# Hybrid block: attention and matrix-memory branches, gated projections, partly Strassen matmuls

A Trainium2 kernel in Tile, and a series of changes to it. Each change is traced through the code, then its result is given.

The first phase normalizes and modulates the input into `hTh` and `hTl`, a high and a low part whose three cross products give the precise matmuls. The second phase walks `NG` steps: each step splits the weights of step `g + A` with `A` = 4, multiplies those of step `g`, and calls the hooks that `at` registered for it. Weights stream through six `raw` slots, split weights through five `wh` and `wl` slots, results through two `mm` slots and four `aux` slots in PSUM. Large intermediates share the single-slot tags `s0` to `s6` and `bias`, so a tile enters only after the last read of the tile before it. Chunks named in `STRASSEN` take 14 steps, form seven block products and need sums of weight blocks and of `hT` quadrants beforehand.

## The inputs

The reference program's inputs, by name, type and shape:

~~~text
x: float32 [1, 256, 1024]
c: float32 [1, 1024]
w_ada: float32 [1, 1024, 3072]
b_ada: float32 [1, 3072]
norm_w: float32 [1, 1024]
w_in: float32 [1, 1024, 11272]
q_norm_w: float32 [1, 128]
k_norm_w: float32 [1, 128]
rel_bias: float32 [32, 8]
conv_w: float32 [1, 4, 2048]
conv_b: float32 [1, 2048]
b_igate: float32 [1, 4]
b_fgate: float32 [1, 4]
ml_norm_w: float32 [1, 1024]
w_att_proj: float32 [1, 1024, 1024]
w_ml_proj: float32 [1, 1024, 1024]
w_out: float32 [1, 1024, 1024]
~~~

## The kernel

This version passes the check below. Parts that the changes do not touch are left out, as marked.

~~~python
import math
from contextlib import ExitStack
import concourse.bass as bass
import concourse.tile as tile
from concourse import mybir
from concourse._compat import with_exitstack
from concourse.masks import make_identity
F32 = mybir.dt.float32
F32R = mybir.dt.float32r
AF = mybir.ActivationFunctionType
OP = mybir.AluOpType
AX = mybir.AxisListType
D = 1024
S = 256
KT = 8
AH, AD = 8, 128
MH, MD = 4, 256
EPS = 1e-6
NEG = -1e30
BUCKETS = 32
RING, WS_AT = 1152, 80
COL = dict(qa=0, ka=1024, va=2048, za=3072, qm=4096, km=5120, vm=6144, zm=7168, om=8192,
           ig=9216, fg=9220, ga=9224, gm=10248)
D_IN = 11272
P_NW, P_SH, P_SC, P_GT, NPRM = 0, 8, 16, 24, 32
# ... lines 26 to 31 left out
WARM = 1
KX = 248
NR = 1536 + KX + 8
def rel_bucket_starts():
    first, ratio = BUCKETS // 2, math.log(128 / (BUCKETS // 2))
    out = []
    for dist in range(S):
        if dist < first:
            out.append(dist)
        else:
            out.append(min(first + int(math.log(dist / first) / ratio * (BUCKETS - first) + 1e-9),
                           BUCKETS - 1))
    return out
@with_exitstack
def tile_hybrid(ctx: ExitStack, tc: tile.TileContext, x, c, params, params2, rel_t, w_row, ada_mod, ada_gate,
                w_in, w_att_proj, w_ml_proj, w_out, out):
    nc = tc.nc
    PS = bass.MemoryType.PSUM
# ... lines 50 to 55 left out
    consts = ctx.enter_context(tc.tile_pool(name="consts", bufs=1))
    rawp = ctx.enter_context(tc.tile_pool(name="rawp", bufs=6))
    dram = ctx.enter_context(tc.tile_pool(name="dram", bufs=1, space=bass.MemoryType.DRAM))
    ctx.enter_context(tc.manual_schedule())
    ident = consts.tile([128, 128], F32, name="ident")
    ones = consts.tile([128, 128], F32, name="ones")
    prm = consts.tile([128, NPRM], F32, name="prm")
    prm2 = consts.tile([128, NPRM2], F32, name="prm2")
    relT = consts.tile([AH, BUCKETS], F32, name="relT")
    rvec = consts.tile([AH, 384], F32, name="rvec")
    hTh = consts.tile([128, KT, S], F32R, name="hTh")
    hTl = consts.tile([128, KT, S], F32R, name="hTl")
    Ab = consts.tile([128, KT], F32, name="Ab")
    Bb = consts.tile([128, KT], F32, name="Bb")
    b1 = consts.tile([128, KT], F32, name="b1")
    mhalf = consts.tile([128, 16], F32, name="mhalf")
    qns = consts.tile([128, 1], F32, name="qns")
    ssx = consts.tile([128, 2], F32, name="ssx")
    rsx = consts.tile([128, 2], F32, name="rsx")
    rvd = dram.tile([32, AH, 384], F32, name="rvd")
    bgt = prm2[:36, P_G:P_G + 1]
    p1 = ExitStack()
    ph = p1.enter_context(tc.tile_pool(name="ph1", bufs=1, reuse_waits="tile"))
    pp = p1.enter_context(tc.tile_pool(name="ps1", bufs=1, space=PS))
    xt = ph.tile([128, 2, D], F32, name="xt")
    xnT = ph.tile([128, KT, S], F32, name="xnT")
# ... lines 82 to 92 left out
    def load_ada(k):
        t = ph.tile([128, 2, D], F32, name="adat", bufs=4)
        for s in (1, 0):
            nc.sync.dma_start(t[:, s], ada_mod[k, s])
        adat[k] = t
    def load_row(k):
        t = rawp.tile([128, 2048], F32, name="raw")
        for c0, c1 in ((0, 512), (512, NR)) if k < 4 else ((0, NR),):
            nc.sync.dma_start(t[:, c0:c1], w_row[k, :, c0:c1])
        wrow[k] = t
    def modulation(k):
        kc = slice(k, k + 1)
        for s, m, b, r in ((1, prm[:, P_NW + k:P_NW + k + 1], b1[:, kc], Ab), (0, 1.0, prm[:, P_SH + k:P_SH + k + 1], Bb)):
            nc.vector.tensor_tensor_reduce(sq[:, 1], adat[k][:, s], cb, m, b, OP.mult, OP.add, r[:, kc])
    sums = {}
    def modulation_sum(k, s):
        if s:
            sums[k] = ph.tile([128, 2], F32, name="sums", bufs=2)
        nc.vector.tensor_tensor_reduce(sq[:, 1], adat[k][:, s], cb, 1.0, 0.0, OP.mult, OP.add, sums[k][:, s:s + 1])
    def modulation_scale(k):
        kc = slice(k, k + 1)
        nc.scalar.activation(Ab[:, kc], sums[k][:, 1:2], AF.Identity, scale=prm[:, P_NW + k:P_NW + k + 1], bias=b1[:, kc])
    def modulation_shift(k):
        kc = slice(k, k + 1)
        nc.scalar.activation(Bb[:, kc], sums[k][:, 0:1], AF.Identity, bias=prm[:, P_SH + k:P_SH + k + 1])
    def modulate(k, parts="ij"):
        kc = slice(k, k + 1)
        if "i" in parts:
            nc.scalar.activation(hTh[:, k], xnT[:, k], AF.Identity, scale=Ab[:, kc], bias=Bb[:, kc])
        if "j" not in parts:
            return
        hf[k] = ph.tile([128, S], F32, name="hf", bufs=2)
        nc.scalar.activation(hf[k], xnT[:, k], AF.Identity, scale=Ab[:, kc], bias=Bb[:, kc])
    def modulate_low(k):
        nc.vector.tensor_tensor(hTl[:, k], hf[k], hTh[:, k].bitcast(F32), op=OP.subtract)
    def split_hi(k, c0, c1, copy=nc.scalar.copy):
        if k not in wsp:
            wsp[k] = (ph.tile([128, NR], F32R, name="wrh", bufs=3), ph.tile([128, NR], F32R, name="wrl", bufs=3))
        copy(wsp[k][0][:, c0:c1], wrow[k][:, c0:c1])
    def split_low(k, e, c0, c1):
        h, l = wsp[k]
        cs = slice(c0, c1)
        e.tensor_tensor(l[:, cs], wrow[k][:, cs], h[:, cs].bitcast(F32), op=OP.subtract)
    def mm_row(k, ch, passes=(0, 1, 2)):
        h, l = wsp[k]
        n = 512 if ch < 3 else NR - 1536
        cs = slice(ch * 512, ch * 512 + n)
        ops = ((hTh, h), (hTl, h), (hTh, l)) if ch else ((hTh, h), (hTh, l), (hTl, h))
        for i in passes:
            a, b = ops[i]
            for t in range(2):
                nc.tensor.matmul(pm[ch][:, t], a[:, k, t * 128:(t + 1) * 128], b[:, cs],
                                 start=k == 0 and i == 0 and (ch < 3 or t == 0),
                                 stop=k == KT - 1 and i == 2 and (ch < 3 or t == 1), skip_group_check=ch == 3)
    lp = [0]
    def next_loads(n):
        while n and lp[0] < len(P1_LOADS):
            (load_ada if P1_LOADS[lp[0]][0] == "A" else load_row)(int(P1_LOADS[lp[0]][1]))
            lp[0] += 1
            n -= 1
    next_loads(4)
    diag = ph.tile([128, 2, 128], F32, name="diag")
    sq = ph.tile([128, 2, D], F32, name="sq")
    cb = ph.tile([128, D], F32, name="cb")
    pp.tile([128, 512], F32, name="aux1")
    pp.tile([128, 1024], F32, name="pm1")
    pp.tile([128, 512], F32, name="pg")
    pw = pp.tile([128, 2, 512], F32, name="warm", tag="pm0")
    def keep_clock(n):
        for _ in range(n):
            nc.tensor.matmul(pw[:, 0, 0:128], ident, ident, start=True, stop=True)
    keep_clock(WARM)
    pc = [pp.tile([128, 512], F32, name="pc0", tag="pg"), pp.tile([128, D], F32, name="pc1", tag="pm2")]
    for n in range(2):
        nc.tensor.matmul(pc[n][:, 0:512], ones[0:1, :], crow[:, n * 512:(n + 1) * 512], start=True, stop=True)
    def root(t):
        nc.gpsimd.tensor_tensor(rsx[:, t:t + 1], ssx[:, t:t + 1], mhalf[:, 0:1], op=OP.pow)
# ... lines 170 to 180 left out
    def x_transposes(kp):
        pa = pp.tile([128, 2, 256], F32, name="xps", tag=("pm1", "aux1", "pg", "aux1")[kp])
        for t in range(2):
            for kk in range(2):
                k = 2 * kp + kk
                o, v = pa[:, kk, t * 128:(t + 1) * 128], xt[:, t, k * 128:(k + 1) * 128]
                nc.tensor.matmul(o, v, diag[:, t], start=t == 0 and kk == 0, stop=t == 1 and kk == 1,
                                 skip_group_check=True)
        xps[kp] = pa
    def x_copy(kp):
        nc.scalar.copy(xnT[:, 2 * kp:2 * kp + 2, :], xps[kp])
    pm = [None, None, None, None]
    def open_banks(last):
        if last:
            pm[3] = pp.tile([128, 2, NR - 1536], F32, name="pg")
        for i in () if last else (0, 1, 2):
            pm[i] = pp.tile([128, 2, 512], F32, name=f"pm{i}", tag=f"pm{i}")
    def some(*what):
        return lambda k: [mm_row(k, ch, (i,)) for ch, i in what]
    def rel_prep(part):
        bk = rel_bucket_starts()
        for b in range(8 * part, 8 * part + 8):
            ds_ = [d for d in range(S) if bk[d] == b]
            m0, m1 = 255 - max(ds_), 255 - min(ds_) + 1
            nc.gpsimd.tensor_copy(rvec[:, m0:m1], relT[:, b:b + 1].to_broadcast([AH, m1 - m0]))
    def late_params():
        nc.sync.dma_start(prm2, params2)
    def q_scale():
        nc.vector.tensor_scalar(qns, prm2[:, P_QN:P_QN + 1], AD ** -0.5, None, op0=OP.mult)
    def rel_write():
        nc.sync.dma_start(rvd.rearrange("b h m -> h b m"), rvec[:, None, :].to_broadcast([AH, 32, 384]))
    for step in P1_STEPS:
        op, k = step[0], int(step[1])
        if op == "L":
            next_loads(k)
        else:
            dict(C=modulation, H=modulate, R=rel_prep, K=keep_clock, T=x_transposes, t=x_copy, B=open_banks,
                 w=lambda k: split_hi(k, 0, 512), x=lambda k: split_hi(k, 512, 1024), y=lambda k: split_hi(k, 1024, NR),
                 U=lambda k: split_low(k, nc.vector, 0, 512), z=lambda k: split_low(k, nc.vector, 512, 1024),
                 v=lambda k: split_low(k, nc.vector, 1024, NR), G=modulate_low,
                 c=lambda k: modulation_sum(k, 1), k=lambda k: modulation_sum(k, 0),
                 a=modulation_scale, b=modulation_shift, i=lambda k: modulate(k, "i"), j=lambda k: modulate(k, "j"),
                 P=lambda k: mm_row(k, 0), Q=lambda k: mm_row(k, 1, (0, 1)), q=lambda k: mm_row(k, 1, (2,)),
                 N=lambda k: mm_row(k, 2), M=lambda k: mm_row(k, 3),
                 n=some((2, 0), (2, 1), (3, 0), (3, 1)), m=some((2, 2), (3, 2)),
                 e=some((0, 0), (0, 1), (0, 2), (1, 0), (1, 1), (1, 2), (2, 0), (2, 1), (3, 0), (3, 1), (2, 2), (3, 2))
                 )[op](k)
    chunks = []
    STRASSEN = ('zm', 'om')
    def seg(kind, src, c0, name, stat=None):
        if name in STRASSEN:
            chunks.append(dict(kind="str", src=src, c0=c0, half=0, n=512, name=name, stat=stat))
            return
        for hf in range(2):
            chunks.append(dict(kind=kind, src=src, c0=c0, half=hf, n=512, name=name, stat=stat))
    chunks.append(dict(kind="tok", src=win, c0=COL["ka"] + KX, half=1, n=512 - KX, name="ka", stat=None))
    seg("tok", win, COL["va"], "va")
    seg("ws", win, COL["za"], "za")
    seg("ws", win, COL["qm"], "qm")
    seg("ws", win, COL["km"], "km")
    seg("ws", watt, 0, "att", "ya")
    seg("tok", win, COL["zm"], "zm")
    seg("tok", win, COL["vm"], "vm")
    seg("tok", win, COL["om"], "om")
    seg("ws", win, COL["ga"], "ga")
    seg("ws", win, COL["gm"], "gm")
    seg("ws", wml, 0, "ml", "ym")
    seg("tok", wout, 0, "out", "y")
    NCH = len(chunks)
    C, step0, owner = {}, [], []
    for i, ch in enumerate(chunks):
        C[ch["name"], ch["half"]] = i
        step0.append(len(owner))
        owner.extend([i] * (14 if ch["kind"] == "str" else 4))
    NG = len(owner)
    for nm in STRASSEN:
        C[nm, 1] = C[nm, 0]
    def start(name, half=0):
        return step0[C[name, half]]
    def done(name, half):
        return step0[C[name, half]] + (14 if name in STRASSEN else 4)
    loads = []
    raw_of = {}
    last_use = {}
    def add_load(fn):
        loads.append(fn)
        return len(loads) - 1
    def raw_tile():
        return rawp.tile([128, 2048], F32, name="raw")
    rawt = {}
    def mk_single(c0, n, q):
        def f():
            t = raw_tile()
            v = t.rearrange("p (k n) -> p k n", k=4)
            nc.sync.dma_start(v[:, :, 0:n], win[:, 4 * q:4 * q + 4, c0:c0 + n])
            return v
        return f
    def mk_pair(src, c0, kp):
        def f():
            t = raw_tile()
            v = t.rearrange("p (k n) -> p k n", k=2)
            nc.sync.dma_start(v, src[:, 2 * kp:2 * kp + 2, c0:c0 + 1024])
            return v
        return f
    def mk_quarter(src, c0, r, h):
        def f():
            v = raw_tile().rearrange("p (k n) -> p k n", k=4)
            nc.sync.dma_start(v, src[:, 4 * r:4 * r + 4, c0 + 512 * h:c0 + 512 * h + 512])
            return v
        return f
    NSINGLE = 3
    GSEG = ("gm", "gm", "ml", "ml")
    gate_loads = []
    blocks = {}
    for i, ch in enumerate(chunks):
        if i < NSINGLE:
            for q in range(2):
                li = add_load(mk_single(ch["c0"] + 512 * ch["half"], ch["n"], q))
                for g in (2 * q, 2 * q + 1):
                    raw_of[step0[i] + g] = (li, slice(2 * (g % 2), 2 * (g % 2) + 2), slice(0, ch["n"]))
                last_use[li] = step0[i] + 2 * q + 1
        elif ch["kind"] == "str":
            for r, h, last in ((0, 0, 7), (0, 1, 3), (1, 1, 13), (1, 0, 11)):
                blocks[ch["name"], r, h] = li = add_load(mk_quarter(ch["src"], ch["c0"], r, h))
                last_use[li] = step0[i] + last
        elif ch["half"] == 0:
            for _ in range(GSEG.count(ch["name"])):
                gate_loads.append(add_load(mk_pair(ada_gate, 0, len(gate_loads))))
            for kp in range(4):
                li = add_load(mk_pair(ch["src"], ch["c0"], kp))
                for hf in range(2):
                    raw_of[step0[i + hf] + kp] = (li, slice(0, 2), slice(hf * 512, hf * 512 + 512))
                last_use[li] = step0[i + 1] + kp
    xload = add_load(lambda: None)
    issued = [0]
    def issue(n):
        while issued[0] < min(n, len(loads) - 1):
            rawt[issued[0]] = loads[issued[0]]()
            issued[0] += 1
# ... lines 320 to 325 left out
    hl = ctx.enter_context(tc.tile_pool(name="hl", bufs=1, reuse_waits="tile"))
    ps = ctx.enter_context(tc.tile_pool(name="ps", bufs=1, space=PS, reuse_waits="tile"))
    SL = {}
    FREE = {'s2': 112, 's1': 96, 's4': 48}
    def free(tag):
        if tag in FREE:
            hl.tile([128, FREE.pop(tag)], F32, name="free_" + tag, bufs=1)
    def slot(tag, shape, dt, name):
        free(tag)
        return hl.tile(shape, dt, name=name, tag=tag, bufs=1)
    def aux(shape):
        return ps.tile(shape, F32, name="aux", bufs=4)
    whl = {}
    HB = 5
    pool_lo = set()
    for nm in ("qm", "km"):
        for hf in range(2):
            pool_lo.update((done(nm, hf) + 3, done(nm, hf) + 4))
    def split(g, between=()):
        ch = chunks[owner[g]]
        if ch["kind"] == "str":
            j = g - step0[owner[g]]
            w = form(ch["name"], j // 2)[:, 2 * (j % 2):2 * (j % 2) + 2]
        else:
            li, ks, cs = raw_of[g]
            w = rawt[li][:, ks, cs]
        n = ch["n"]
        at0 = WS_AT if ch["kind"] == "ws" else 0
        h = hl.tile([128, RING], F32R, name="wh", bufs=HB)[:, at0:at0 + 1024].rearrange("p (k n) -> p k n", k=2)[:, :, 0:n]
        l = hl.tile([128, RING], F32R, name="wl", bufs=HB)[:, at0:at0 + 1024].rearrange("p (k n) -> p k n", k=2)[:, :, 0:n]
        nc.scalar.copy(h, w)
        for fn, a in between:
            fn(*a)
        e = nc.gpsimd if g in pool_lo else nc.vector
        e.tensor_tensor(l, w, h.bitcast(F32), op=OP.subtract)
        whl[g] = (h, l)
    hooks, hooks_between = {}, {}
    def at(step, fn, *a):
        hooks.setdefault(step, []).append((fn, a))
    def between(step, fn, *a):
        hooks_between.setdefault(step, []).append((fn, a))
    T = {}
    def block(name, r, h):
        return rawt[blocks[name, r, h]]
    def form(name, p):
        if p == 4:
            return T["t1", name]
        return block(name, *((0, 0), (0, 1), (1, 0), (0, 0), None, (1, 0), (1, 1))[p])
    def sum_forms(name, which, u):
        src, c0 = chunks[C[name, 0]]["src"], chunks[C[name, 0]]["c0"]
        def dram(r, h):
            return src[:, 4 * r:4 * r + 4, c0 + 512 * h:c0 + 512 * h + 512]
        if which == 0:
            T["t1", name] = slot("bias", [128, 4, 512], F32, "t1")
            nc.sync.dma_start(T["t1", name], dram(0, 0))
            return
        o, i = {1: (lambda: T["t1", name], lambda: dram(0, 1)), 3: (lambda: block(name, 0, 1), lambda: dram(1, 1)),
                2: (lambda: block(name, 0, 0), lambda: block(name, 0, 1)),
                4: (lambda: block(name, 1, 0), lambda: block(name, 0, 0))}[which]
        nc.gpsimd.dma_start(o(), i(), accum_op=OP.add)
    def left_sums():
        Sh = hl.tile([128, 48 + 4 * 512], F32R, name="Sh")[:, 48:].rearrange("p (s k m) -> p s k m", s=4, k=4)
        Sl = hl.tile([128, 4 * 512], F32R, name="Sl").rearrange("p (s k m) -> p s k m", s=4, k=4)
        r = slot("bias", [128, 4, 4, 128], F32, "lsum")
        q = [(slice(4 * (i % 2), 4 * (i % 2) + 4), slice(128 * (i // 2), 128 * (i // 2) + 128)) for i in range(4)]
        for i in range(4):
            nc.gpsimd.tensor_tensor(r[:, i], hTh[:, q[i][0], q[i][1]].bitcast(F32), hTl[:, q[i][0], q[i][1]].bitcast(F32),
                                    op=OP.add)
        nc.gpsimd.tensor_tensor(r[:, 3], r[:, 2], r[:, 3], op=OP.subtract)
        nc.gpsimd.tensor_tensor(r[:, 2], r[:, 0], r[:, 2], op=OP.subtract)
        nc.gpsimd.tensor_tensor(r[:, 0], r[:, 3], r[:, 0], op=OP.subtract)
        nc.gpsimd.tensor_tensor(r[:, 1], r[:, 1], r[:, 0], op=OP.add)
        T["Sh"], T["Sl"], T["lsum"] = Sh, Sl, r
    def left_split(i):
        nc.scalar.copy(T["Sh"][:, i], T["lsum"][:, i])
        nc.gpsimd.tensor_tensor(T["Sl"][:, i], T["lsum"][:, i], T["Sh"][:, i].bitcast(F32), op=OP.subtract)
    def left(p, k):
        i = (None, 2, None, 0, 3, None, 1)[p]
        if i is not None:
            return T["Sh"][:, i, k], T["Sl"][:, i, k]
        k, t = ((k, 0), None, (4 + k, 0), None, None, (4 + k, 1))[p]
        return hTh[:, k, t * 128:(t + 1) * 128], hTl[:, k, t * 128:(t + 1) * 128]
    def str_evac(ci, p):
        ch, (ba, bb) = chunks[ci], mmt[ci]
        put = PIECE[ch["name"]]
        if p == 0:
            T["pa"] = hl.tile([128, 2, 512], F32, name="pa", tag="scr", bufs=2)
            nc.scalar.copy(T["pa"][:, 0], ba[:, 0])
        elif p == 1:
            nc.vector.tensor_tensor(T["pa"][:, 1], ba[:, 1], T["pa"][:, 0], op=OP.add)
        elif p == 2:
            put(ba[:, 0], 0, 0)
        elif p == 3:
            T["pu"] = hl.tile([128, 2, 512], F32, name="pu", tag="scr", bufs=2)
            for i in (1, 0):
                nc.vector.tensor_tensor(T["pu"][:, i], bb[:, 1], T["pa"][:, i], op=OP.add)
        elif p == 4:
            nc.vector.tensor_tensor(T["pu"][:, 1], bb[:, 0], T["pu"][:, 1], op=OP.subtract)
# ... lines 424 to 430 left out
    def put_zm(v, t, h):
        if "zm" not in T:
            T["zm"] = slot("s1", [128, 2, D], F32, "zmt")
        nc.scalar.activation(T["zm"][:, t, h * 512:h * 512 + 512], v, AF.Silu)
    def put_om(v, t, h):
        if "om" not in T:
            T["om"] = slot("s2", [128, 2, D], F32, "omt")
        nc.scalar.activation(T["om"][:, t, h * 512:h * 512 + 512], v, AF.Sigmoid)
    def put_vm(v, t, h):
        if "vm" not in T:
            T["vm"] = slot("s0", [128, 2, MH, MD + 2], F32R, "vaug")
            T["vml"] = slot("s6", [128, 2, MH, MD], F32R, "vml")
            nc.gpsimd.tensor_copy(T["vm"][:, :, :, MD:MD + 2],
                                  ones[:, 0:16].rearrange("p (t h n) -> p t h n", t=2, h=MH))
        v, hs = v.rearrange("p (h d) -> p h d", d=MD), slice(2 * h, 2 * h + 2)
        nc.scalar.copy(T["vm"][:, t, hs, 0:MD], v)
        nc.vector.tensor_tensor(T["vml"][:, t, hs], v, T["vm"][:, t, hs, 0:MD].bitcast(F32), op=OP.subtract)
    PIECE = dict(zm=put_zm, om=put_om, vm=put_vm)
    def qk_evac(ps_t, which, half, c0=0, n=512):
        if which + "t" not in T:
            T[which + "t"] = slot("s0" if which == "q" else "s1", [128, 2, 2, 512], F32, which + "t")
            T[which + "T"] = slot("s2" if which == "q" else "s3", [128, AH, S], F32, which + "T")
        nc.scalar.copy(T[which + "t"][:, half, :, c0:c0 + n], ps_t[:, :, 0:n])
    def qk_ms(which, half):
        sqt = hl.tile([128, 2, 512], F32, name="sqt", tag="scr", bufs=2)
        nc.scalar.activation(sqt, T[which + "t"][:, half], AF.Square)
        ms = hl.tile([128, 8], F32, name="ms", bufs=4)
        nc.vector.tensor_reduce(ms, sqt.rearrange("p t (h d) -> p (t h) d", d=AD), axis=AX.X, op=OP.add)
        nc.gpsimd.tensor_scalar(ms, ms, 1.0 / AD, EPS, op0=OP.mult, op1=OP.add)
        nc.gpsimd.tensor_tensor(ms, ms, mhalf[:, 0:8], op=OP.pow)
        T["ms", which, half] = ms
    def qk_norm(which, half):
        v = T[which + "t"][:, half].rearrange("p t (h d) -> p (t h) d", d=AD)
        nc.vector.tensor_tensor(v, v, T["ms", which, half].unsqueeze(2).to_broadcast([128, 8, AD]), op=OP.mult)
    def qk_T(which, half):
        tok, dst = T[which + "t"], T[which + "T"]
        sc = qns if which == "q" else prm2[:, P_KN:P_KN + 1]
        for h0 in (4 * half, 4 * half + 2):
            pa = aux([128, 2, 256])
            for hh in range(2):
                for t in range(2):
                    nc.tensor.transpose(pa[:, hh, t * 128:(t + 1) * 128],
                                        tok[:, half, t, (h0 % 4 + hh) * 128:(h0 % 4 + hh + 1) * 128], ident)
            nc.scalar.activation(dst[:, h0:h0 + 2, :], pa, AF.Copy, scale=sc)
    def bias_read():
        L = 384
        Tb = slot("bias", [128, AH, S], F32, "Tb")
        for a in range(4):
            src = bass.AP(tensor=rvd.tensor, offset=rvd.offset + 127 - 32 * a,
                          ap=[[AH * L - 1, 32], [L, AH], [1, S]])
            nc.sync.dma_start(Tb[32 * a:32 * a + 32], src)
        T["Tb"] = Tb
    f = slice(32, 36)
    def gates_evac():
        gt = hl.tile([128, 2, 2, 32], F32, name="gt")
        nc.gpsimd.memset(gt, 0.0)
        nc.scalar.copy(gt[:, :, :, 0:4], pm[3][:, :, KX:KX + 8].rearrange("p t (g h) -> p t g h", g=2))
        T["gt"] = gt.rearrange("p t g h -> p t (g h)")
    def gates_0():
        G = slot("s6", [36, 8, S], F32, "G")
        T["G"] = G
        pa = aux([36, S])
        for t in range(2):
            nc.tensor.transpose(pa[:, t * 128:(t + 1) * 128], T["gt"][:, t, 0:36], ident)
        nc.scalar.activation(G[f, 0], pa[f], AF.Identity, bias=bgt[f])
        nc.scalar.activation(G[0:4, 0], pa[0:4], AF.Identity, bias=bgt[0:4])
    def gates_1():
        G = T["G"]
        nc.scalar.activation(G[f, 1], G[f, 0], AF.Abs)
        nc.scalar.activation(G[f, 1], G[f, 1], AF.Exp, scale=-1.0)
        nc.gpsimd.memset(G[0:4, 2], 0.0)
        nc.gpsimd.tensor_scalar(G[f, 2], G[f, 1], 1.0, None, op0=OP.add)
        nc.gpsimd.tensor_scalar(G[f, 4], G[f, 2], -1.0, None, op0=OP.add)
        nc.gpsimd.tensor_tensor(G[f, 4], G[f, 4], G[f, 1], op=OP.subtract)
        nc.gpsimd.tensor_scalar(G[f, 5], G[f, 0], 0.0, None, op0=OP.min)
    def gates_2():
        G = T["G"]
        nc.scalar.activation(G[f, 3], G[f, 2], AF.Ln)
    def gates_3():
        G = T["G"]
        nc.scalar.activation(G[f, 2], G[f, 3], AF.Exp, scale=-1.0)
        nc.gpsimd.tensor_tensor(G[f, 4], G[f, 4], G[f, 2], op=OP.mult)
        nc.gpsimd.tensor_tensor(G[f, 3], G[f, 3], G[f, 4], op=OP.subtract)
        nc.gpsimd.tensor_tensor(G[f, 5], G[f, 5], G[f, 3], op=OP.subtract)
    def gates_copy():
        G = T["G"]
        nc.scalar.copy(G[0:4, 1], G[f, 5])
    def gates_4():
        G = T["G"]
        nc.vector.tensor_tensor_scan(G[0:4, 3], G[0:4, 1], G[0:4, 2], 0.0, op0=OP.add, op1=OP.add)
        GE = hl.tile([36, S], F32, name="GE")
        T["GE"] = GE
        nc.gpsimd.memset(GE, 0.0)
        nc.vector.tensor_tensor(GE[0:4], G[0:4, 0], G[0:4, 3], op=OP.subtract)
        nc.vector.tensor_tensor_scan(G[0:4, 4], GE[0:4], GE[0:4], 0.0, op0=OP.max, op1=OP.max)
    def gates_5():
        G = T["G"]
        nc.vector.tensor_scalar(G[0:4, 5], G[0:4, 4], -1.0, None, op0=OP.mult)
        nc.vector.tensor_tensor(G[0:4, 6], G[0:4, 3], G[0:4, 4], op=OP.add)
        nc.scalar.activation(T["GE"][32:36], G[0:4, 6], AF.Exp, scale=-1.0)
        T["md"] = dram.tile([4, S], F32, name="md")
        nc.sync.dma_start(T["md"], G[0:4, 5])
    def gates_6():
        NM = hl.tile([128, MH, 384], F32, name="NM")
        T["NM"] = NM
        md = T["md"]
        nc.sync.dma_start(NM[:, :, 0:S], bass.AP(tensor=md.tensor, offset=md.offset,
                                                 ap=[[0, 128], [S, MH], [1, S]]))
    def gates_7():
        NM = T["NM"]
        nc.gpsimd.tensor_copy(NM[:, :, 256:384], NM[:, :, 128:256])
        for c0 in (0, 256):
            nc.gpsimd.affine_select(NM[:, :, c0:c0 + 128], NM[:, :, c0:c0 + 128], pattern=[[0, MH], [1, 128]],
                                    compare_op=OP.is_ge, fill=NEG, base=0, channel_multiplier=-1)
    def gates_T():
        pa = aux([128, 2, 64])
        for t in range(2):
            nc.tensor.transpose(pa[:, t, 0:36], T["GE"][:, t * 128:(t + 1) * 128], ident[:36, :36])
        gc = hl.tile([128, 2, 36], F32, name="gc")
        nc.vector.tensor_copy(gc, pa[:, :, 0:36])
        T["gc"] = gc
    def gates_D():
        DT = T["NM"]
        for h in range(MH):
            nc.scalar.activation(DT[:, h, 0:256], DT[:, h, 0:256], AF.Exp, bias=T["gc"][:, 0, h:h + 1])
            nc.scalar.activation(DT[:, h, 256:384], DT[:, h, 256:384], AF.Exp, bias=T["gc"][:, 1, h:h + 1])
    def att_qk(h):
# ... lines 558 to 563 left out
        P = hl.tile([128, 384], F32, name="P", bufs=3)
        st = hl.tile([128, 4], F32, name="st", bufs=3)
# ... lines 566 to 570 left out
    def att_exp(h):
        P, st = T["P", h]
        nc.scalar.activation(P[:, 0:256], P[:, 0:256], AF.Exp, scale=-1.0, bias=st[:, 0:1], accum_out=st[:, 2:3])
        nc.scalar.activation(P[:, 256:384], P[:, 256:384], AF.Exp, scale=-1.0, bias=st[:, 1:2],
                             accum_out=st[:, 3:4])
    def att_norm(h):
        P, st = T["P", h]
        nc.vector.reciprocal(st[:, 2:4], st[:, 2:4])
        nc.vector.tensor_scalar(P[:, 0:256], P[:, 0:256], st[:, 2:3], None, op0=OP.mult)
        nc.vector.tensor_scalar(P[:, 256:384], P[:, 256:384], st[:, 3:4], None, op0=OP.mult)
    def att_PT(h):
        P = T["P", h][0]
        pa = aux([128, 384])
        nc.tensor.transpose(pa[:, 0:128], P[:, 256:384], ident)
        nc.tensor.transpose(pa[:, 128:256], P[:, 0:128], ident)
        nc.tensor.transpose(pa[:, 256:384], P[:, 128:256], ident)
        nc.scalar.copy(T["PT"][:, h], pa)
    def att_av(h0):
# ... lines 589 to 599 left out
        yf = hl.tile([128, 2, 256], F32, name="yf", tag="scr", bufs=2)
# ... lines 601 to 604 left out
    def ev_va(pt, half):
        if half == 0:
            T["va"] = slot("s4", [128, 2, D], F32, "vat")
        nc.scalar.copy(T["va"][:, :, half * 512:half * 512 + 512], pt)
    def ev_za(pt, half):
        if half == 0:
            T["za"] = slot("s0", [128, AH, S], F32, "zat")
        nc.scalar.activation(T["za"][:, 4 * half:4 * half + 4], pt, AF.Silu)
    def conv(pt, half, nm, q):
        if nm not in T:
            T[nm] = slot("s3" if nm == "qm" else "s0", [128, KT, S], F32, nm + "T")
        base = (0 if nm == "qm" else 8) + 4 * half
        ii = (2 * q, 2 * q + 1)
        def col(r):
            return prm2[:, r:r + 1]
# ... lines 620 to 622 left out
        for j in (2, 1, 0):
            sh = 3 - j
            for i in ii:
                d = T[nm][:, 4 * half + i, sh:]
                nc.vector.scalar_tensor_tensor(d, pt[:, i, :S - sh], col(P_CW + 16 * j + base + i), d,
                                               op0=OP.mult, op1=OP.add)
    def conv_silu(half, nm, q):
        d = T[nm][:, 4 * half + 2 * q:4 * half + 2 * q + 2]
        nc.scalar.activation(d, d, AF.Silu)
    def ev_att(pt, half):
        if half == 0:
            T["att"] = slot("s4", [128, KT, S], F32, "attT")
        nc.scalar.copy(T["att"][:, 4 * half:4 * half + 4], pt)
    def ev_zm(pt, half):
        if half == 0:
            T["zm"] = slot("s1", [128, 2, D], F32, "zmt")
        nc.scalar.activation(T["zm"][:, :, half * 512:half * 512 + 512], pt, AF.Silu)
    def ev_vm(pt, half):
        if half == 0:
            T["vm"] = slot("s0", [128, 2, MH, MD + 2], F32R, "vaug")
            T["vml"] = slot("s6", [128, 2, MH, MD], F32R, "vml")
            nc.gpsimd.tensor_copy(T["vm"][:, :, :, MD:MD + 2],
                                  ones[:, 0:16].rearrange("p (t h n) -> p t h n", t=2, h=MH))
        v, hs = pt.rearrange("p t (h d) -> p t h d", d=MD), slice(2 * half, 2 * half + 2)
        nc.scalar.copy(T["vm"][:, :, hs, 0:MD], v)
        nc.vector.tensor_tensor(T["vml"][:, :, hs], v, T["vm"][:, :, hs, 0:MD].bitcast(F32), op=OP.subtract)
    def ev_om(pt, half):
        if half == 0:
            T["om"] = slot("s2", [128, 2, D], F32, "omt")
        nc.scalar.activation(T["om"][:, :, half * 512:half * 512 + 512], pt, AF.Sigmoid)
    def ev_ga(pt, half):
        if half == 0:
            T["ga"] = slot("s5", [128, KT, S], F32, "gat")
        v = T["ga"][:, 4 * half:4 * half + 4]
        nc.scalar.activation(v, pt, AF.Sigmoid)
        nc.gpsimd.tensor_tensor(v, v, T["att"][:, 4 * half:4 * half + 4], op=OP.mult)
    def ev_gm(pt, half):
        if half == 0:
            T["gm"] = slot("s1", [128, KT, S], F32, "gmt")
        nc.scalar.activation(T["gm"][:, 4 * half:4 * half + 4], pt, AF.Sigmoid)
    def ev_ml(pt, half):
        if half == 0:
            T["yh"], T["yl"] = hTh, hTl
        for q in range(2):
            ks = slice(4 * half + 2 * q, 4 * half + 2 * q + 2)
            yf = hl.tile([128, 2, 256], F32, name="yf", tag="scr", bufs=2)
            nc.vector.tensor_tensor(yf, pt[:, 2 * q:2 * q + 2], T["gm"][:, ks], op=OP.mult)
            nc.vector.tensor_tensor(yf, yf, T["ga"][:, ks], op=OP.add)
            nc.scalar.copy(T["yh"][:, ks], yf)
            nc.vector.tensor_tensor(T["yl"][:, ks], yf, T["yh"][:, ks].bitcast(F32), op=OP.subtract)
    def ml_scores(h):
        qm, km = T["qm"], T["km"]
        pa = aux([128, 384])
        for kt in range(2):
            ct = 2 * h + kt
            nc.tensor.matmul(pa[:, 0:256], km[:, ct, 0:128], qm[:, ct, :], start=kt == 0, stop=kt == 1)
        for kt in range(2):
            ct = 2 * h + kt
            nc.tensor.matmul(pa[:, 256:384], km[:, ct, 128:256], qm[:, ct, 128:256], start=kt == 0, stop=kt == 1)
        nc.vector.scalar_tensor_tensor(T["NM"][:, h], pa, MD ** -0.5, T["NM"][:, h], op0=OP.mult, op1=OP.mult)
        if "SDh" not in T:
            SD = slot("s5", [128, 2, MH, 384], F32R, "SD")
# ... lines 685 to 687 left out
    def ml_num(h):
        SDh, SDl, vm, vml, so = T["SDh"], T["SDl"], T["vm"], T["vml"], T["om"]
        if "den" not in T:
            T["den"] = hl.tile([128, 2, MH], F32, name="den")
            T["ssq"] = hl.tile([128, 2, MH], F32, name="ssq")
        for t in range(2):
            pa = aux([128, MD + 2])
            for s in range(t + 1):
                cs = slice(256, 384) if s else slice(t * 128, t * 128 + 128)
                nc.tensor.matmul(pa, SDh[:, h, cs], vm[:, s, h, :], start=s == 0, stop=False)
                nc.tensor.matmul(pa[:, 0:MD], SDh[:, h, cs], vml[:, s, h, :], start=False, stop=False)
                nc.tensor.matmul(pa, SDl[:, h, cs], vm[:, s, h, :], start=False, stop=s == t)
            u = so[:, t, h * MD:(h + 1) * MD]
            nc.vector.tensor_tensor(u, pa[:, 0:MD], u, op=OP.mult)
            nc.scalar.activation(T["den"][:, t, h:h + 1], pa[:, MD:MD + 1], AF.Abs)
            sqm = hl.tile([128, MD], F32, name="sqm", bufs=2)
            nc.scalar.activation(sqm, u, AF.Square, accum_out=T["ssq"][:, t, h:h + 1])
    def ml_y(hp):
# ... lines 706 to 708 left out
        r = hl.tile([128, 2, 2], F32, name="r", bufs=2)
        f = hl.tile([128, 2, 2], F32, name="f", bufs=2)
# ... lines 711 to 717 left out
        for t in range(2):
            for hh in range(2):
                h = 2 * hp + hh
                u = so[:, t, h * MD:(h + 1) * MD]
                nc.vector.scalar_tensor_tensor(u, u, f[:, t, hh:hh + 1], sz[:, t, h * MD:(h + 1) * MD],
                                               op0=OP.mult, op1=OP.mult)
    def ml_T(kp):
        if kp == 0:
            T["ymh"] = slot("s0", [128, KT, S], F32R, "ymh")
# ... lines 727 to 738 left out
    def gate_init():
        T["cb"] = slot("bias", [128, D], F32, "cbg")
        T["gcol"] = hl.tile([128, KT], F32, name="gcol")
        nc.scalar.dma_start(T["cb"], bass.AP(tensor=c.tensor, offset=c.offset, ap=[[0, 128], [1, D]]))
    def gate_acc(j):
        w = rawt[gate_loads[j // 2]][:, j % 2]
        nc.vector.tensor_tensor_reduce(w, w, T["cb"], 1.0, prm[:, P_GT + j:P_GT + j + 1], OP.mult, OP.add,
                                       T["gcol"][:, j:j + 1])
    def gate_write():
        T["gd"] = dram.tile([KT, 128], F32, name="gd")
        nc.sync.dma_start(T["gd"].rearrange("k p -> p k"), T["gcol"])
    def gate_read():
        gd = T["gd"]
        T["gateb"] = slot("s4", [128, D], F32, "gateb")
        nc.sync.dma_start(T["gateb"], bass.AP(tensor=gd.tensor, offset=gd.offset, ap=[[0, 128], [1, D]]))
    def load_x():
        t = raw_tile()
        T["x"] = t.rearrange("p (t d) -> p t d", t=2)
        nc.sync.dma_start(T["x"], x2)
    def ev_out(pt, c0, n, t):
        cs = slice(c0, c0 + n)
        o = hl.tile([128, n], F32, name="o", tag="scr", bufs=2)
        nc.vector.tensor_tensor(o, pt, T["gateb"][:, cs], op=OP.mult)
        nc.vector.tensor_tensor(o, o, T["x"][:, t, cs], op=OP.add)
        nc.sync.dma_start(o2[:, t, cs], o)
    EV = dict(va=ev_va, za=ev_za, att=ev_att,
# ... lines 765 to 786 left out
    for step, fn in ((5, gates_1), (8, gates_2), (10, gates_3), (12, gates_copy), (13, gates_4), (15, gates_5),
                     (17, gates_6), (17, gates_T), (18, gates_7), (21, gates_D)):
        at(step, fn)
    for nm in ("qm", "km"):
        for hf in range(2):
            s = done(nm, hf)
            for q in range(2):
                at(s + q, lambda i, *a: conv(mmt[i], *a), C[nm, hf], hf, nm, q)
                at(s + q + 1, conv_silu, hf, nm, q)
    for q in range(2):
        at(done("za", 0) + 1 + q, att_av, 2 * q)
        at(done("za", 1) + 1 + q, att_av, 4 + 2 * q)
    s = done("km", 0)
    at(s + 3, ml_scores, 0)
    at(s + 4, ml_scores, 1)
    s = done("km", 1)
    at(s + 3, ml_scores, 2)
    at(s + 4, ml_scores, 3)
    at(start("ga") - 2, gate_init)
    gate_left = {}
    for q in range(4):
        s = start("ga") + 4 + 2 * q
        at(s, gate_acc, 2 * q)
        at(s + 1, gate_acc, 2 * q + 1)
        gate_left[s + 1] = gate_loads[q]
    at(start("gm") + 4, gate_write)
    at(start("gm") + 6, gate_read)
    at(start("qm") - 2, left_sums)
    for i, j in enumerate((2, 0, 3, 1)):
        at(start("qm") + 2 + 4 * i, left_split, j)
    for nm in STRASSEN:
        s = start(nm)
        for w, u, g in ((0, 0, -8), (3, 0, -6), (1, 0, -5), (2, 0, -3), (4, 0, 1)):
            at(s + g, sum_forms, nm, w, u)
    for hp in range(2):
        s = done("om", hp)
        if "om" in STRASSEN:
            for i in range(2):
                at(s + 1 + hp + max(hp, i), ml_num, 2 * hp + i)
                at(s + 8 + 4 * hp, ml_T, 2 * hp + i)
            at(s + 3 + 2 * hp, ml_y, hp)
            continue
        at(s + 1, ml_num, 2 * hp)
        at(s + 2, ml_num, 2 * hp + 1)
        at(s + 3, ml_y, hp)
        at(s + 7, ml_T, 2 * hp)
        at(s + 8, ml_T, 2 * hp + 1)
    A = HB - 1
    cons = {}
    for li, g in last_use.items():
        cons.setdefault(g, []).append(li)
    consumed = set()
    mmt = {}
    def pump():
        n = 0
        while n in consumed:
            n += 1
        issue(n + 6)
    ps.tile([128, 512], F32, name="aux", bufs=4)
    early = {1: [(qk_evac, (pm[0], "q", 0))], 3: [(qk_evac, (pm[1], "q", 1)), (qk_ms, ("q", 0))]}
    stat = dict(ya=("yah", "yal"), ym=("ymh", "yml"), y=("yh", "yl"))
    for g in range(A):
        split(g)
# ... lines 850 to 853 left out
    for g in range(NG):
        ci = owner[g]
        kp = g - step0[ci]
        ch = chunks[ci]
        if ch["kind"] == "str" and kp and kp % 2 == 0:
            str_evac(ci, kp // 2 - 1)
        if g + A < NG:
            split(g + A, hooks_between.get(g, []))
            consumed.update(li for li in cons.get(g + A, []) if li not in gate_loads)
        if kp == 0:
# ... lines 864 to 876 left out
            if ch["kind"] == "str":
                mmt[ci] = [ps.tile(sh, F32, name="mm", bufs=2) for _ in range(2)]
            elif ci < NCH - 1:
                mmt[ci] = ps.tile(sh, F32, name="mm", bufs=2)
# ... lines 881 to 921 left out
    for t, c0, n in ((0, 0, 512), (1, 0, 256), (1, 256, 256)):
        pt = ps.tile([128, n], F32, name="mm", bufs=2)
# ... lines 924 to 931 left out
_OUTS = [((1, 256, 1024), 'float32')]
# ... lines 933 to 949 left out
def kernel(**inputs):
# ... lines 951 to 957 left out
    for name, a in _lay_out(**{k: _np.asarray(v) for k, v in inputs.items()}).items():
        a = _np.ascontiguousarray(a)
        arrays[f"in_{name}_dram"] = a
        args.append(nc.dram_tensor(f"in_{name}_dram", a.shape, _mybir.dt.from_np(a.dtype), kind="ExternalInput").ap())
    for i, (shape, dtype) in enumerate(_OUTS):
        dt = _mybir.dt.from_np(_np.dtype(dtype))
        args.append(nc.dram_tensor(f"out_{i}_dram", shape, dt, kind="ExternalOutput").ap())
# ... lines 965 to 969 left out
~~~

## The check

Each version is built for the chip and then run in the instruction-level simulator with its race detector on. The run must end, and the outputs must be finite and agree with the reference within bounds. A version can fail by a data race (a PSUM bank conflict among them), a semaphore race, a deadlock, NaN or inf, wrong values, a read of memory that it has not written, or a refusal by the build. The simulator fills memory that was never written with NaN and refuses most reads of bytes that still belong to an earlier tile. Tile gives a tile its slot at its first write; tiles of one tag take their slots in the order in which the code first writes them, while other ready work may be reordered; a deadlock over slots is found when the kernel is built.

## Change 1, to the kernel above

~~~diff
--- before.py
+++ after.py
@@ -300,7 +300,7 @@
                     raw_of[step0[i] + g] = (li, slice(2 * (g % 2), 2 * (g % 2) + 2), slice(0, ch["n"]))
                 last_use[li] = step0[i] + 2 * q + 1
         elif ch["kind"] == "str":
-            for r, h, last in ((0, 0, 7), (0, 1, 3), (1, 1, 13), (1, 0, 11)):
+            for r, h, last in ((0, 0, 7), (0, 1, 3), (1, 1, 13), (1, 0, 5)):
                 blocks[ch["name"], r, h] = li = add_load(mk_quarter(ch["src"], ch["c0"], r, h))
                 last_use[li] = step0[i] + last
         elif ch["half"] == 0:
@@ -368,21 +368,17 @@
     def block(name, r, h):
         return rawt[blocks[name, r, h]]
     def form(name, p):
-        if p == 4:
-            return T["t1", name]
-        return block(name, *((0, 0), (0, 1), (1, 0), (0, 0), None, (1, 0), (1, 1))[p])
+        if p in (4, 5):
+            return T["t1" if p == 4 else "t4", name]
+        return block(name, *((0, 0), (0, 1), (1, 0), (0, 0), None, None, (1, 1))[p])
     def sum_forms(name, which, u):
-        src, c0 = chunks[C[name, 0]]["src"], chunks[C[name, 0]]["c0"]
-        def dram(r, h):
-            return src[:, 4 * r:4 * r + 4, c0 + 512 * h:c0 + 512 * h + 512]
-        if which == 0:
-            T["t1", name] = slot("bias", [128, 4, 512], F32, "t1")
-            nc.sync.dma_start(T["t1", name], dram(0, 0))
-            return
-        o, i = {1: (lambda: T["t1", name], lambda: dram(0, 1)), 3: (lambda: block(name, 0, 1), lambda: dram(1, 1)),
-                2: (lambda: block(name, 0, 0), lambda: block(name, 0, 1)),
-                4: (lambda: block(name, 1, 0), lambda: block(name, 0, 0))}[which]
-        nc.gpsimd.dma_start(o(), i(), accum_op=OP.add)
+        us = slice(2 * u, 2 * u + 2)
+        if which in (1, 4) and u == 0:
+            T[f"t{which}", name] = slot("bias" if which == 1 else "s3", [128, 4, 512], F32, f"t{which}")
+        o, a, b = {1: ("t1", (0, 0), (0, 1)), 3: ((0, 1), (0, 1), (1, 1)), 2: ((0, 0), "t1", (1, 1)),
+                   4: ("t4", (0, 0), (1, 0))}[which]
+        o, a, b = ((T[i, name] if isinstance(i, str) else block(name, *i))[:, us] for i in (o, a, b))
+        nc.vector.tensor_tensor(o, a, b, op=OP.add)
     def left_sums():
         Sh = hl.tile([128, 48 + 4 * 512], F32R, name="Sh")[:, 48:].rearrange("p (s k m) -> p s k m", s=4, k=4)
         Sl = hl.tile([128, 4 * 512], F32R, name="Sl").rearrange("p (s k m) -> p s k m", s=4, k=4)
@@ -809,14 +805,14 @@
         at(s, gate_acc, 2 * q)
         at(s + 1, gate_acc, 2 * q + 1)
         gate_left[s + 1] = gate_loads[q]
-    at(start("gm") + 4, gate_write)
-    at(start("gm") + 6, gate_read)
-    at(start("qm") - 2, left_sums)
+    at(start("ml"), gate_write)
+    at(start("ml") + 2, gate_read)
+    at(start("qm"), left_sums)
     for i, j in enumerate((2, 0, 3, 1)):
-        at(start("qm") + 2 + 4 * i, left_split, j)
+        at(start("qm") + 1 + i, left_split, j)
     for nm in STRASSEN:
         s = start(nm)
-        for w, u, g in ((0, 0, -8), (3, 0, -6), (1, 0, -5), (2, 0, -3), (4, 0, 1)):
+        for w, u, g in ((1, 0, -8), (1, 1, -7), (3, 0, -6), (3, 1, -5), (2, 0, -4), (2, 1, -3), (4, 0, -2), (4, 1, -1)):
             at(s + g, sum_forms, nm, w, u)
     for hp in range(2):
         s = done("om", hp)
~~~

The Strassen weight sums move from accumulating DMAs to `nc.vector.tensor_tensor` on halves of the loaded blocks, with the fourth sum in a new tile `t4` of tag `s3`, and `left_sums`, `left_split`, `gate_write` and `gate_read` are retimed. Two things are to be checked: whether each half of block `(0, 0)` is split raw before `sum_forms` overwrites it, and whether every earlier `s3` tile is fully read before `t4` is written.

`split(g + A, ...)` with `A` = 4 stands ahead of the hooks of its step, so with s = `start(nm)` the split of step s + j is written in step s + j - 4. Form 0 is block `(0, 0)` raw: half 0 is split in s-4, half 1 in s-3. `sum_forms` with `which` 2 overwrites half 0 at s-4 and half 1 at s-3, as hooks below the split. Copy and subtract both read `w` there, so the tracked dependency puts the overwrite after them. Form 3 reads the sum in s+2 and s+3.

In `s3`, `kT` is followed by `qmT`, which `conv` creates from step 24, so `kT` has left by then. The last printed read of `qmT` is `ml_scores` at `done("km", 1)` + 4 = 40. For `zm`, s = 44, and `t4` is first written at 42. Form 5 reads it in steps 50 and 51; `om`, s = 66, writes its own at 64.

The retimed hooks fit: `left_split` ends at 24 before `t1` at 36, and `gate_write` at 96 follows `gate_acc` at 84 to 91.

Verdict: it passes the check.

Result: the version passed the check.

## Change 2, to the kernel above

~~~diff
--- before.py
+++ after.py
@@ -802,30 +802,24 @@
     s = done("km", 1)
     at(s + 3, ml_scores, 2)
     at(s + 4, ml_scores, 3)
-    at(start("ga") - 2, gate_init)
+    at(start("ga"), gate_init)
     gate_left = {}
-    for q in range(4):
-        s = start("ga") + 4 + 2 * q
+    for q, nm in enumerate(GSEG):
+        s = start(nm) - 4 + 2 * (q % 2)
         at(s, gate_acc, 2 * q)
         at(s + 1, gate_acc, 2 * q + 1)
         gate_left[s + 1] = gate_loads[q]
-    at(start("gm") + 4, gate_write)
-    at(start("gm") + 6, gate_read)
-    at(start("qm") - 2, left_sums)
+    at(start("ml"), gate_write)
+    at(start("ml") + 2, gate_read)
+    at(start("qm"), left_sums)
     for i, j in enumerate((2, 0, 3, 1)):
-        at(start("qm") + 2 + 4 * i, left_split, j)
+        at(start("qm") + 1 + i, left_split, j)
     for nm in STRASSEN:
         s = start(nm)
         for w, u, g in ((0, 0, -8), (3, 0, -6), (1, 0, -5), (2, 0, -3), (4, 0, 1)):
             at(s + g, sum_forms, nm, w, u)
     for hp in range(2):
-        s = done("om", hp)
-        if "om" in STRASSEN:
-            for i in range(2):
-                at(s + 1 + hp + max(hp, i), ml_num, 2 * hp + i)
-                at(s + 8 + 4 * hp, ml_T, 2 * hp + i)
-            at(s + 3 + 2 * hp, ml_y, hp)
-            continue
+        s = done("om", hp) + (4 * hp if "om" in STRASSEN else 0)
         at(s + 1, ml_num, 2 * hp)
         at(s + 2, ml_num, 2 * hp + 1)
         at(s + 3, ml_y, hp)
~~~

The change reschedules `gate_init`, `gate_acc`, `gate_write`, `gate_read`, `left_sums` and `left_split`, and spreads `ml_num`, `ml_y` and `ml_T` of the second head pair four steps after the first. Two things are to be checked: whether the last `ml_num` reads of `SD` can complete without waiting on `ev_ga`, whose `gat` takes tag `s5`, and whether each gate load is issued before its `gate_acc`.

`done("om", hp)` is 80, so `ml_num` stands at 81, 82, 85 and 86. The matmuls of `ga` half 0 fill steps 80 to 83, and `ev_ga` reads their finished result, so heads 0 and 1, with their ScalarE reads of `aux`, precede it. Heads 2 and 3 take two `aux` tiles each, four in all, and `aux` has `bufs=4`. Their matmuls need no slot that a ScalarE read behind `ev_ga` would free. The projections in steps 84 to 86 use weights split in steps 80 to 82 and the `mm` slot that half 0 does not hold. TensorE thus finishes the reads of `SD`, and `gat` gets `s5`.

By the order of `add_load`, the gate loads are 38, 39, 44 and 45, and `pump` issues through n + 5. The last `om` block is split in step 66 + 13 - 4 = 75, giving n = 34 and loads through 39; `gate_acc` uses them from 84 and 86. The `ga` loads finish in 80 to 83, and `gate_left` names 38 for step 85 and 39 for step 87, which opens 44 and 45. Their `gate_acc` calls start at 92 and 94, and `gate_write` follows at 96.

Verdict: it passes the check.

Result: the version passed the check.

## Change 3, on top of change 2

~~~diff
--- before.py
+++ after.py
@@ -226,7 +226,7 @@
                  e=some((0, 0), (0, 1), (0, 2), (1, 0), (1, 1), (1, 2), (2, 0), (2, 1), (3, 0), (3, 1), (2, 2), (3, 2))
                  )[op](k)
     chunks = []
-    STRASSEN = ('zm', 'om')
+    STRASSEN = ('zm', 'vm', 'om')
     def seg(kind, src, c0, name, stat=None):
         if name in STRASSEN:
             chunks.append(dict(kind="str", src=src, c0=c0, half=0, n=512, name=name, stat=stat))
@@ -372,19 +372,15 @@
             return T["t1", name]
         return block(name, *((0, 0), (0, 1), (1, 0), (0, 0), None, (1, 0), (1, 1))[p])
     def sum_forms(name, which, u):
-        src, c0 = chunks[C[name, 0]]["src"], chunks[C[name, 0]]["c0"]
-        def dram(r, h):
-            return src[:, 4 * r:4 * r + 4, c0 + 512 * h:c0 + 512 * h + 512]
-        if which == 0:
+        us = slice(2 * u, 2 * u + 2)
+        if which == 1 and u == 0:
             T["t1", name] = slot("bias", [128, 4, 512], F32, "t1")
-            nc.sync.dma_start(T["t1", name], dram(0, 0))
-            return
-        o, i = {1: (lambda: T["t1", name], lambda: dram(0, 1)), 3: (lambda: block(name, 0, 1), lambda: dram(1, 1)),
-                2: (lambda: block(name, 0, 0), lambda: block(name, 0, 1)),
-                4: (lambda: block(name, 1, 0), lambda: block(name, 0, 0))}[which]
-        nc.gpsimd.dma_start(o(), i(), accum_op=OP.add)
+        o, a, b = {1: (None, (0, 0), (0, 1)), 3: ((0, 1), (0, 1), (1, 1)), 2: ((0, 0), None, (1, 1)),
+                   4: ((1, 0), (0, 0), (1, 0))}[which]
+        o, a, b = ((T["t1", name] if i is None else block(name, *i))[:, us] for i in (o, a, b))
+        nc.gpsimd.tensor_tensor(o, a, b, op=OP.add)
     def left_sums():
-        Sh = hl.tile([128, 48 + 4 * 512], F32R, name="Sh")[:, 48:].rearrange("p (s k m) -> p s k m", s=4, k=4)
+        Sh = hl.tile([128, 64 + 4 * 512], F32R, name="Sh")[:, 64:].rearrange("p (s k m) -> p s k m", s=4, k=4)
         Sl = hl.tile([128, 4 * 512], F32R, name="Sl").rearrange("p (s k m) -> p s k m", s=4, k=4)
         r = slot("bias", [128, 4, 4, 128], F32, "lsum")
         q = [(slice(4 * (i % 2), 4 * (i % 2) + 4), slice(128 * (i // 2), 128 * (i // 2) + 128)) for i in range(4)]
@@ -508,7 +504,7 @@
         nc.scalar.activation(G[f, 3], G[f, 2], AF.Ln)
     def gates_3():
         G = T["G"]
-        nc.scalar.activation(G[f, 2], G[f, 3], AF.Exp, scale=-1.0)
+        nc.vector.reciprocal(G[f, 2], G[f, 2])
         nc.gpsimd.tensor_tensor(G[f, 4], G[f, 4], G[f, 2], op=OP.mult)
         nc.gpsimd.tensor_tensor(G[f, 3], G[f, 3], G[f, 4], op=OP.subtract)
         nc.gpsimd.tensor_tensor(G[f, 5], G[f, 5], G[f, 3], op=OP.subtract)
@@ -811,12 +807,12 @@
         gate_left[s + 1] = gate_loads[q]
     at(start("ml"), gate_write)
     at(start("ml") + 2, gate_read)
-    at(start("qm"), left_sums)
+    at(start("att"), left_sums)
     for i, j in enumerate((2, 0, 3, 1)):
-        at(start("qm") + 1 + i, left_split, j)
+        at(start("att") + 1 + i, left_split, j)
     for nm in STRASSEN:
         s = start(nm)
-        for w, u, g in ((0, 0, -8), (3, 0, -6), (1, 0, -5), (2, 0, -3), (4, 0, 1)):
+        for w, u, g in ((1, 0, -7), (1, 1, -6), (3, 0, -5), (3, 1, -5), (2, 0, -4), (2, 1, -3), (4, 0, 0), (4, 1, 1)):
             at(s + g, sum_forms, nm, w, u)
     for hp in range(2):
         s = done("om", hp) + (4 * hp if "om" in STRASSEN else 0)
~~~

The change adds `vm` to `STRASSEN`, forms the weight sums with `nc.gpsimd.tensor_tensor`, moves `left_sums` and `left_split` to `att`, pads `Sh` further and uses a reciprocal in `gates_3`. Two things are to be checked: whether every `left_split` read of `lsum` can complete before `t1` takes tag `bias`, and whether each half of blocks `(0, 0)` and `(1, 0)` is split raw before `sum_forms` overwrites it.

`start("att")` is 36, so `left_sums` writes `lsum` in tag `bias` at 36 and the four `left_split` calls stand at 37, 38, 39 and 40. Each reads `T["lsum"][:, i]` in a `nc.scalar.copy` and again in a `nc.gpsimd.tensor_tensor`. `start("zm")` is 44, so `sum_forms` with `which` 1 and `u` 0 stands at 37. It takes `t1` from `bias`, `bufs=1`, and writes it with `nc.gpsimd.tensor_tensor`.

That write waits for the one slot. `lsum` holds it until the GpSimd subtracts of steps 38, 39 and 40 have read it. Under `tc.manual_schedule()` those three stand behind the `t1` write on GpSimd, and the Trainium skill ("PSUM — Partial Sum Buffer") calls that queue strict FIFO. The write waits for reads that wait for the write.

The raw splits are sound: with s = `start(nm)`, block `(0, 0)` is split in s-4 and s-3 and block `(1, 0)` in s and s+1, each half ahead of its overwriting hook in the same step. The circle in `bias` stops the build.

Verdict: it deadlocks.

Result: the version deadlocked.

~~~text
DeadlockException: Deadlock detected!
Tile t1_1972 (needed by I-1973, InstTensorTensor from kernel.py::381) is waiting for a slot of tag 'bias' of pool 'hl' (bufs=1); all of that tag's slots are held by lsum_1922.
Tile raw_2244 (needed by I-2245, InstDMACopy from kernel.py::288) is waiting for a slot of tag 'raw' (without tag= or offset=, a tile's tag is its name) of pool 'rawp' (bufs=6); all of that tag's slots are held by raw_1702, raw_1732, raw_1931, raw_1974, raw_2008, raw_2050.
If the tiles on a line above must be live at the same time, raise bufs= for their tag or give some of them another tag.
  line 955, in kernel: with _tile.TileContext(nc) as tc:
~~~

## Change 4, on top of change 1

~~~diff
--- before.py
+++ after.py
@@ -798,18 +798,18 @@
     s = done("km", 1)
     at(s + 3, ml_scores, 2)
     at(s + 4, ml_scores, 3)
-    at(start("ga") - 2, gate_init)
+    at(start("ga"), gate_init)
     gate_left = {}
-    for q in range(4):
-        s = start("ga") + 4 + 2 * q
+    for q, nm in enumerate(GSEG):
+        s = start(nm) - 4 + 2 * (q % 2)
         at(s, gate_acc, 2 * q)
         at(s + 1, gate_acc, 2 * q + 1)
         gate_left[s + 1] = gate_loads[q]
-    at(start("ml"), gate_write)
-    at(start("ml") + 2, gate_read)
-    at(start("qm"), left_sums)
+    at(start("gm") + 4, gate_write)
+    at(start("gm") + 6, gate_read)
+    at(start("qm") - 2, left_sums)
     for i, j in enumerate((2, 0, 3, 1)):
-        at(start("qm") + 1 + i, left_split, j)
+        at(start("qm") + 2 + 4 * i, left_split, j)
     for nm in STRASSEN:
         s = start(nm)
         for w, u, g in ((1, 0, -8), (1, 1, -7), (3, 0, -6), (3, 1, -5), (2, 0, -4), (2, 1, -3), (4, 0, -2), (4, 1, -1)):
~~~

The change starts `gate_init` later, places the `gate_acc` calls by `GSEG` before `gm` and `ml`, and moves `gate_write`, `gate_read`, `left_sums` and `left_split` to other steps. Two things are to be checked: whether all `left_split` reads of `lsum` precede the first write of `t1` in tag `bias`, and whether all eight columns of `gcol` are written by `gate_acc` before `gate_write` reads them.

`start("qm")` is 20, so `left_sums` writes `lsum` at 18 and `left_split` reads it at 22, 26, 30 and 34. `start("zm")` is 44, and the first `sum_forms` for `t1`, offset -8, stands at 36 and runs on VectorE. All four reads of `lsum` come earlier in the code, so the `bias` slot is free for `t1`.

`gate_init` creates `gcol` at 80 and no printed line clears it. With `start("gm")` = 88 and `start("ml")` = 96, the `GSEG` loop gives s = 84, 86, 92 and 94. Columns 0 to 3 are therefore written at 84 to 87, and columns 4 to 7 at 92 to 95.

`gate_write` stands at `start("gm") + 4` = 92, and its `nc.sync.dma_start(T["gd"].rearrange("k p -> p k"), T["gcol"])` reads all `KT` = 8 columns. Dependencies order this DMA only after writers earlier in the code. Even with column 4 counted as written, columns 5, 6 and 7 follow at 93, 94 and 95. The DMA reads three unwritten columns of `gcol`, which `gate_read` would carry into the gate.

Verdict: it reads memory that it has not written, or goes out of bounds.

Result: the version read memory that it had not written, or went out of bounds.

~~~text
RuntimeError: Attempt to read data for sbuf tensor gcol_2696 (id: 346) accessed memory that's partially uninitialized
~~~

## Change 5, on top of change 2

~~~diff
--- before.py
+++ after.py
@@ -226,7 +226,7 @@
                  e=some((0, 0), (0, 1), (0, 2), (1, 0), (1, 1), (1, 2), (2, 0), (2, 1), (3, 0), (3, 1), (2, 2), (3, 2))
                  )[op](k)
     chunks = []
-    STRASSEN = ('zm', 'om')
+    STRASSEN = ('zm', 'vm', 'om')
     def seg(kind, src, c0, name, stat=None):
         if name in STRASSEN:
             chunks.append(dict(kind="str", src=src, c0=c0, half=0, n=512, name=name, stat=stat))
@@ -372,19 +372,15 @@
             return T["t1", name]
         return block(name, *((0, 0), (0, 1), (1, 0), (0, 0), None, (1, 0), (1, 1))[p])
     def sum_forms(name, which, u):
-        src, c0 = chunks[C[name, 0]]["src"], chunks[C[name, 0]]["c0"]
-        def dram(r, h):
-            return src[:, 4 * r:4 * r + 4, c0 + 512 * h:c0 + 512 * h + 512]
-        if which == 0:
+        us = slice(2 * u, 2 * u + 2)
+        if which == 1 and u == 0:
             T["t1", name] = slot("bias", [128, 4, 512], F32, "t1")
-            nc.sync.dma_start(T["t1", name], dram(0, 0))
-            return
-        o, i = {1: (lambda: T["t1", name], lambda: dram(0, 1)), 3: (lambda: block(name, 0, 1), lambda: dram(1, 1)),
-                2: (lambda: block(name, 0, 0), lambda: block(name, 0, 1)),
-                4: (lambda: block(name, 1, 0), lambda: block(name, 0, 0))}[which]
-        nc.gpsimd.dma_start(o(), i(), accum_op=OP.add)
+        o, a, b = {1: (None, (0, 0), (0, 1)), 3: ((0, 1), (0, 1), (1, 1)), 2: ((0, 0), None, (1, 1)),
+                   4: ((1, 0), (0, 0), (1, 0))}[which]
+        o, a, b = ((T["t1", name] if i is None else block(name, *i))[:, us] for i in (o, a, b))
+        nc.gpsimd.tensor_tensor(o, a, b, op=OP.add)
     def left_sums():
-        Sh = hl.tile([128, 48 + 4 * 512], F32R, name="Sh")[:, 48:].rearrange("p (s k m) -> p s k m", s=4, k=4)
+        Sh = hl.tile([128, 64 + 4 * 512], F32R, name="Sh")[:, 64:].rearrange("p (s k m) -> p s k m", s=4, k=4)
         Sl = hl.tile([128, 4 * 512], F32R, name="Sl").rearrange("p (s k m) -> p s k m", s=4, k=4)
         r = slot("bias", [128, 4, 4, 128], F32, "lsum")
         q = [(slice(4 * (i % 2), 4 * (i % 2) + 4), slice(128 * (i // 2), 128 * (i // 2) + 128)) for i in range(4)]
@@ -662,7 +658,9 @@
         nc.scalar.activation(T["gm"][:, 4 * half:4 * half + 4], pt, AF.Sigmoid)
     def ev_ml(pt, half):
         if half == 0:
-            T["yh"], T["yl"] = hTh, hTl
+            for nm, tag, at0 in (("yh", "s2", 16), ("yl", "s6", 48)):
+                t = slot(tag, [128, at0 + KT * S], F32R, nm)
+                T[nm] = t[:, at0:].rearrange("p (k s) -> p k s", k=KT)
         for q in range(2):
             ks = slice(4 * half + 2 * q, 4 * half + 2 * q + 2)
             yf = hl.tile([128, 2, 256], F32, name="yf", tag="scr", bufs=2)
@@ -816,7 +814,7 @@
         at(start("qm") + 1 + i, left_split, j)
     for nm in STRASSEN:
         s = start(nm)
-        for w, u, g in ((0, 0, -8), (3, 0, -6), (1, 0, -5), (2, 0, -3), (4, 0, 1)):
+        for w, u, g in ((1, 0, -7), (1, 1, -6), (3, 0, -5), (3, 1, -5), (2, 0, -4), (2, 1, -3), (4, 0, 0), (4, 1, 1)):
             at(s + g, sum_forms, nm, w, u)
     for hp in range(2):
         s = done("om", hp) + (4 * hp if "om" in STRASSEN else 0)
~~~

The change adds `vm` to `STRASSEN`, forms the weight sums with `nc.gpsimd.tensor_tensor`, pads `Sh` further, and gives `yh` and `yl` their own tiles in tags `s2` and `s6`. Two things are to be checked: whether the earlier tiles of `s2` and `s6` can be released when `ev_ml` first writes, and whether each half of blocks `(0, 0)` and `(1, 0)` is split raw before `sum_forms` overwrites it.

With three 14-step chunks `om` fills steps 72 to 85 and `ml` 102 to 109. In `s2` the last printed tile before `yh` is `omt`; its users are `ml_num` at 87, 88, 91 and 92, `ml_y` at 89 and 93, and `ml_T`, whose last call is at 98. In `s6` `vml` follows `G` and is last read by `ml_num` at 92. `ev_ml` reads the finished half 0, whose matmuls end in step 105, so those readers all precede its first write. The half 1 matmuls, 106 to 109, use weights split in 102 to 105 and do not wait on it either.

With s = `start(nm)`, block `(0, 0)` is split raw in s-4 and s-3, and `which` 2 overwrites half 0 at s-4 and half 1 at s-3. Block `(1, 0)`, form 2, is split in s and s+1, and `which` 4 overwrites its halves at s and s+1. The split stands ahead of the hooks in each step.

In `bias`, `left_split` ends at 24 before `t1` at 37. Form 4 is split in s+4 and s+5, that is 48 and 49, before the next `t1` at 51.

Verdict: it passes the check.

Result: the version passed the check.

## Change 6, on top of change 5

~~~diff
--- before.py
+++ after.py
@@ -226,7 +226,7 @@
                  e=some((0, 0), (0, 1), (0, 2), (1, 0), (1, 1), (1, 2), (2, 0), (2, 1), (3, 0), (3, 1), (2, 2), (3, 2))
                  )[op](k)
     chunks = []
-    STRASSEN = ('zm', 'vm', 'om')
+    STRASSEN = ('zm',)
     def seg(kind, src, c0, name, stat=None):
         if name in STRASSEN:
             chunks.append(dict(kind="str", src=src, c0=c0, half=0, n=512, name=name, stat=stat))
@@ -504,7 +504,7 @@
         nc.scalar.activation(G[f, 3], G[f, 2], AF.Ln)
     def gates_3():
         G = T["G"]
-        nc.scalar.activation(G[f, 2], G[f, 3], AF.Exp, scale=-1.0)
+        nc.vector.reciprocal(G[f, 2], G[f, 2])
         nc.gpsimd.tensor_tensor(G[f, 4], G[f, 4], G[f, 2], op=OP.mult)
         nc.gpsimd.tensor_tensor(G[f, 3], G[f, 3], G[f, 4], op=OP.subtract)
         nc.gpsimd.tensor_tensor(G[f, 5], G[f, 5], G[f, 3], op=OP.subtract)
@@ -658,9 +658,7 @@
         nc.scalar.activation(T["gm"][:, 4 * half:4 * half + 4], pt, AF.Sigmoid)
     def ev_ml(pt, half):
         if half == 0:
-            for nm, tag, at0 in (("yh", "s2", 16), ("yl", "s6", 48)):
-                t = slot(tag, [128, at0 + KT * S], F32R, nm)
-                T[nm] = t[:, at0:].rearrange("p (k s) -> p k s", k=KT)
+            T["yh"], T["yl"] = hTh, hTl
         for q in range(2):
             ks = slice(4 * half + 2 * q, 4 * half + 2 * q + 2)
             yf = hl.tile([128, 2, 256], F32, name="yf", tag="scr", bufs=2)
@@ -809,9 +807,9 @@
         gate_left[s + 1] = gate_loads[q]
     at(start("ml"), gate_write)
     at(start("ml") + 2, gate_read)
-    at(start("qm"), left_sums)
+    at(start("att"), left_sums)
     for i, j in enumerate((2, 0, 3, 1)):
-        at(start("qm") + 1 + i, left_split, j)
+        at(start("att") + 1 + i, left_split, j)
     for nm in STRASSEN:
         s = start(nm)
         for w, u, g in ((1, 0, -7), (1, 1, -6), (3, 0, -5), (3, 1, -5), (2, 0, -4), (2, 1, -3), (4, 0, 0), (4, 1, 1)):
~~~

The change leaves only `zm` in `STRASSEN`, computes a reciprocal in `gates_3`, returns `yh` and `yl` to `hTh` and `hTl`, and moves `left_sums` and `left_split` to `att`. Two things are to be checked: whether the reciprocal of `G[f, 2]` equals the exponential it replaces and follows the `Ln` read, and whether every `left_split` read of `lsum` can complete before `t1` takes tag `bias`.

`gates_1` sets `G[f, 2]` to 1 plus the exponential at step 5, and `gates_2` reads it for `Ln` into `G[f, 3]` at step 8. `gates_3` at step 10 replaces exp(-ln v) by 1/v in place. The two are mathematically equal, v lies between 1 and 2, and the `Ln` read is earlier in the code, so the tracked dependency holds the overwrite behind it.

`start("att")` is 36: `left_sums` writes `lsum` in `bias` at 36, and `left_split` reads it at 37, 38, 39 and 40, each time with a final `nc.gpsimd.tensor_tensor`. `start("zm")` is 44, and `sum_forms` with `which` 1 stands at 44 - 7 = 37, where `nc.gpsimd.tensor_tensor` first writes `t1`, also in `bias` with `bufs=1`.

The write of `t1` needs the slot of `lsum`. `lsum` is released after the subtracts of steps 38, 39 and 40. Those are GpSimd instructions behind the `t1` write, and `tc.manual_schedule()` keeps the code's order. One slot, one holder, and the holder's last three reads queue behind the waiter: the build finds a deadlock.

Verdict: it deadlocks.

Result: the version deadlocked.

~~~text
DeadlockException: Deadlock detected!
Tile t1_1972 (needed by I-1973, InstTensorTensor from kernel.py::381) is waiting for a slot of tag 'bias' of pool 'hl' (bufs=1); all of that tag's slots are held by lsum_1922.
Tile raw_2244 (needed by I-2245, InstDMACopy from kernel.py::282) is waiting for a slot of tag 'raw' (without tag= or offset=, a tile's tag is its name) of pool 'rawp' (bufs=6); all of that tag's slots are held by raw_1702, raw_1732, raw_1931, raw_1974, raw_2008, raw_2050.
If the tiles on a line above must be live at the same time, raise bufs= for their tag or give some of them another tag.
  line 955, in kernel: with _tile.TileContext(nc) as tc:
~~~
